# A change to a kernel

A Trainium2 kernel in Tile. Each change is traced through the code before it is run; then its result is given, and at the end why.

## The inputs

From the reference program:

~~~python
D_MODEL = 1024
BATCH = 1
SEQ = 512
DEPTH = 2
GRID_W = 64
CTX_LEN = 256
N_EVEN = (DEPTH + 1) // 2
N_ODD = DEPTH // 2
EPS = 1e-6
ML_HEADS = 4
ML_DK = 64
ML_DV = 128
ML_CHUNK = 64
SC_WIDTH = D_MODEL // 2
CONV_K = 3
HYB_SIZES = (ML_HEADS * ML_DK, ML_HEADS * ML_DK, ML_HEADS * ML_DV, ML_HEADS * ML_DV, 4 * ML_HEADS, SC_WIDTH, SC_WIDTH, SC_WIDTH)
HYB_IN = sum(HYB_SIZES)
HYB_OUT = ML_HEADS * ML_DV + SC_WIDTH
ATT_HEADS = 16
KV_HEADS = 4
HEAD_DIM = 64
ATT_IN = (ATT_HEADS + 2 * KV_HEADS) * HEAD_DIM
Q_BLOCK = 128
ROPE_THETA = 10000.0
MLP_HIDDEN = 4 * D_MODEL
MEM_LEN = 256
ROPE_THETA_2 = 500000.0
MLA_HEADS = 8
MLA_NOPE = 64
MLA_ROPE = 32
MLA_V = 64
MLA_Q_LORA = 384
MLA_KV_LORA = 256
DIFF_HEADS = 8
DIFF_D = 64
DIFF_ROT = DIFF_D // 4
MEM_HEADS = 4
MEM_HD = 128
N_BRANCH = 3
D_FF = 4 * D_MODEL
DEEPNORM_ALPHA = (2 * DEPTH) ** 0.25
DEEPNORM_BETA = (8 * DEPTH) ** -0.25
LN_EPS = 1e-5
MLA_OUT = MLA_HEADS * MLA_V
DIFF_QK = DIFF_HEADS * 2 * DIFF_D
def setup_inputs(seed=0):
    out = dict(first_inputs(seed))
    for name, value in second_inputs(seed + 1).items():
        if name != "x":
            out[name + "_2"] = value
    return out
def setup_inputs(seed=0):
    import zlib
    import numpy as np
    out = dict(_drawn_inputs(seed))
    spreads = {}
    factors = {'mlstm_norm_g': 5.931,
     'q_norm_g': 8.0,
     'k_norm_g': 8.0,
     'b_gate_2': 8.0,
     'mla_q_norm_2': 8.0,
     'mla_kv_norm_2': 8.0,
     'mla_w_uq_2': 3.527,
     'diff_lambda_2': 5.394,
     'diff_subln_2': 8.0}
    for name, (base, spread) in spreads.items():
        noise = np.random.default_rng([zlib.crc32(name.encode()), seed]).standard_normal(out[name].shape)
        drawn = base * np.exp(spread * noise) if base else spread * noise
        out[name] = __import__('jax').numpy.asarray(drawn.astype(out[name].dtype))
    for name, factor in factors.items():
        out[name] = (out[name] * factor).astype(out[name].dtype)
    return out
~~~

## The kernel

This version passes the check below. Parts that the changes do not touch are left out, as marked.

~~~python
import math
from contextlib import ExitStack
import numpy as np
import concourse.bass as bass
import concourse.tile as tile
from concourse import mybir
F32 = mybir.dt.float32
F32R = mybir.dt.float32r
I32 = mybir.dt.int32
AF = mybir.ActivationFunctionType
ALU = mybir.AluOpType
AX = mybir.AxisListType
PSUM = bass.MemoryType.PSUM
DRAM = bass.MemoryType.DRAM
P = 128
T = 512
TC = 256
TA = T + TC
KB = 8
# ... lines 20 to 30 left out
    def add(name, src, sub, rows, cols):
        kb = (rows[1] - rows[0]) // P
        t[name] = (kb, len(cols), lambda i: _tiles(sub(i[src])[rows[0]:rows[1]][:, cols]))
# ... lines 34 to 51 left out
        for kk in range(2):
            add(f"hv{half}_{kk}", h, l(0), (kk * 512, (kk + 1) * 512), cols)
    for j in range(4):
        for nm, o in (("ho", 1024), ("hgb", 1552), ("hgc", 2064), ("hu", 2576)):
# ... lines 56 to 99 left out
CHUNKS = _chunk_table()
# ... lines 101 to 108 left out
def _vec_table():
# ... lines 110 to 118 left out
        for nm in ("ln1_g", "ln1_b", "ln2_g", "ln2_b"):
# ... lines 120 to 122 left out
    def rows(i, k):
# ... lines 124 to 148 left out
        for pr in range(2):
# ... lines 150 to 185 left out
    for n, (kb, c, f) in CHUNKS.items():
# ... lines 187 to 255 left out
    def __init__(self, X, H, a, b, key, v=0):
        self.X, self.H, self.sl, self.n, self.key, self.v = X, H, slice(a, b), b - a, key, v
    def act(self):
        return self.H[0][:, :, self.sl], self.H[1][:, :, self.sl]
class Kern:
    RAW, SPL = 4, 3
    POOL_LO = 3
# ... lines 263 to 269 left out
        self.done = set()
# ... lines 271 to 274 left out
    def pool(self, es, name, bufs=1, space=None, side=None):
# ... lines 276 to 281 left out
    def t(self, pool, shape, dt=F32, tag=None, bufs=None):
        self.n += 1
        kw = {}
        if bufs is not None:
            kw["bufs"] = bufs
        return pool.tile(shape, dt, tag=tag or f"t{self.n}", name=f"{tag or 't'}_{self.n}", **kw)
    def mm(self, out, lhsT, rhs, start=True, stop=True):
        self.npe += 1
        self.last = self.nc.tensor.matmul(out, lhsT=lhsT, rhs=rhs, start=start, stop=stop, skip_group_check=True)
    def tp(self, out, in_, ident):
# ... lines 292 to 298 left out
    def cs(self, name, a=0, b=None, rows=P):
        o = CST_OFF[name]
        b = CONSTS[name].shape[1] if b is None else b
        return self.cst[:rows, o + a:o + b]
    def split(self, hi, lo, src, eng=None, add=None):
        nc = self.nc
        if add is None:
            nc.scalar.copy(out=hi, in_=src)
            (eng or nc.vector).tensor_tensor(out=lo, in0=src, in1=hi.bitcast(F32), op=ALU.subtract)
        else:
            nc.scalar.activation(out=hi, in_=src, func=AF.Identity, bias=add)
            nc.vector.scalar_tensor_tensor(out=lo, in0=src, scalar=add, in1=hi.bitcast(F32), op0=ALU.add, op1=ALU.subtract)
    def _dma(self, k):
        n = self.order[k]
        kb, c, _ = CHUNKS[n]
# ... lines 314 to 317 left out
    def _split(self, k):
        n = self.order[k]
        kb, c, _ = CHUNKS[n]
# ... lines 321 to 331 left out
        eng = self.nc.gpsimd if self.POOL_LO and self.nsplit % self.POOL_LO == 0 else self.nc.vector
# ... lines 333 to 346 left out
    def weight(self, name):
        assert self.order[self.pos] == name, (self.order[self.pos], name)
        to = self.pos + 1
        seen = 0
        while to < len(self.order) and seen < 1:
            seen += not self.order[to].startswith("ada")
            to += 1
        self.ahead(max(to, self.spos))
        w = self.spl.pop(self.pos)
        self.pos += 1
        return w
    def ada(self, name):
        nc = self.nc
        w = self.weight(name)[0]
        L, j = int(name[3]), int(name.split("_")[1])
        for v in range(2):
# ... lines 363 to 365 left out
            nc.vector.scalar_tensor_tensor(out=junk, in0=w[:, :1024], scalar=0.5, in1=self.sc[:, v, :], op0=ALU.mult, op1=ALU.mult, accum_out=self.mods[:, L, v, j:j + 1])
    def ada_end(self, L, c0, c1):
        for v in range(2):
            if v == 1 and L == 1:
                c1 = min(c1, 2)
            s = slice(8 * c0, 8 * c1)
# ... lines 372 to 376 left out
    def gemm(self, outs, w, c0, n, acts, ks, start=True, stop=True):
        hi, lo = w[0], w[1]
        for i, (kw, ka) in enumerate(ks):
            a, z = start and i == 0, stop and i == len(ks) - 1
            wh, wl = hi[:, kw, c0:c0 + n], lo[:, kw, c0:c0 + n]
            for o, (ah, al) in zip(outs, acts):
                self.mm(o, wh, ah[:, ka, :], start=a, stop=False)
            for o, (ah, al) in zip(outs, acts):
                self.mm(o, wh, al[:, ka, :], start=False, stop=False)
            for o, (ah, al) in zip(outs, acts):
                self.mm(o, wl, ah[:, ka, :], start=False, stop=z)
            yield 3 * C512 * sum(ah.shape[2] for ah, _ in acts) / 512
    def gemm_tok(self, out, ws, act, tsl, k0s, start=True, stop=True):
        ah, al = act
        nw = len(ws)
        for i, (w, k0) in enumerate(zip(ws, k0s)):
            for kw in range(w[2]):
                a = start and i == 0 and kw == 0
                z = stop and i == nw - 1 and kw == w[2] - 1
                self.mm(out, ah[:, k0 + kw, tsl], w[0][:, kw, :], start=a, stop=False)
                self.mm(out, ah[:, k0 + kw, tsl], w[1][:, kw, :], start=False, stop=False)
                self.mm(out, al[:, k0 + kw, tsl], w[0][:, kw, :], start=False, stop=z)
                yield 3 * C512 * w[3] / 512
    @staticmethod
    def run(g):
        for _ in g:
            pass
    def weave(self, A, G, ratio):
        cost = [0.0, 0.0]
        gens = [A, G]
        blocked = [None, None]
        alive = [True, True]
        while any(alive):
            if blocked[0] in self.done:
                blocked[0] = None
            if blocked[1] in self.done:
                blocked[1] = None
            want = 0 if cost[0] * ratio <= cost[1] else 1
            for who in (want, 1 - want):
                if alive[who] and blocked[who] is None:
                    break
            else:
                raise RuntimeError(f"stuck {blocked} {alive}")
            try:
                r = next(gens[who])
                if isinstance(r, tuple):
                    if r[1] not in self.done:
                        blocked[who] = r[1]
                else:
                    cost[who] += r
# ... lines 427 to 445 stand in the diff
        for j in range(tt // P):
            self.mm(ps[:, w * j:w * (j + 1)], acc[:, j * P:(j + 1) * P], ind)
    def meanvar(self, ps, n, d, eps):
        v = self.t(self.sm, [P, 32], F32, tag="var", bufs=2)[:, :n]
        self.nc.vector.tensor_scalar(out=v, in0=ps, scalar1=1.0 / d, scalar2=eps, op0=ALU.mult, op1=ALU.add)
        return v
    def bcast(self, ps, r, n):
        for j in range(n):
            self.mm(ps[:, j * P:(j + 1) * P], r[:, j:j + 1].to_broadcast([P, P]), self.cs("ident"))
    def tmp(self, wk, n, tag="tmp", bufs=4):
        return self.t(wk, [P, T], tag=tag, bufs=bufs)[:, :n]
    def rms_stats(self, s, pp, wk):
        nc = self.nc
        acc = self.tmp(wk, s.n, "acc", 2)
        for b in range(KB):
            if b == 0:
                nc.scalar.activation(out=acc, in_=s.X[:, b, s.sl], func=AF.Square)
            else:
                q = self.tmp(wk, s.n)
                nc.scalar.activation(out=q, in_=s.X[:, b, s.sl], func=AF.Square)
                nc.vector.tensor_tensor(out=acc, in0=acc, in1=q, op=ALU.add)
        st = self.t(pp, [P, 512], tag="st", bufs=2)
        self.colsum(st, acc, s.n)
        return self.rsqrt(self.meanvar(st[:, :s.n // P], s.n // P, 1024, 1e-6), s.n // P)
    def rms_apply(self, s, r, A, B, pp, wk):
        bc = self.t(pp, [P, 512], tag="st", bufs=2)
        self.bcast(bc, r, s.n // P)
        for b in range(KB):
            x = self.tmp(wk, s.n)
            self.nc.vector.scalar_tensor_tensor(out=x, in0=s.X[:, b, s.sl], scalar=A[:, b:b + 1], in1=bc[:, :s.n], op0=ALU.mult, op1=ALU.mult)
            self.split(s.H[0][:, b, s.sl], s.H[1][:, b, s.sl], x, add=B[:, b:b + 1])
    def rms_cols(self, wk, L, which):
        A = self.t(wk, [P, 2, 8], tag="A")
        c = 24 * which
        for v in range(2):
            if v == 1 and L == 1 and which:
                continue
            self.nc.vector.scalar_tensor_tensor(out=A[:, v, :], in0=self.mods[:, L, v, c + 8:c + 16], scalar=1.0, in1=self.vec(f"n{which + 1}g{L}", 0, 8), op0=ALU.add, op1=ALU.mult)
        return [(A[:, v, :], self.mods[:, L, v, c:c + 8]) for v in range(2)]
    def ln_part(self, s, g, b_, pp, wk, out=None):
# ... lines 486 to 491 left out
        st = self.t(pp, [P, 512], tag="st", bufs=2)
        self.colsum(st, acc, n)
        mu = self.meanvar(st[:, :n // P], n // P, 1024, 0.0)
        bc = self.t(pp, [P, 512], tag="st", bufs=2)
        self.bcast(bc, mu, n // P)
        acc2 = self.tmp(wk, n, "acc", 2)
        for b in range(KB):
            x = X[:, b, s.sl]
            nc.vector.tensor_tensor(out=x, in0=x, in1=bc[:, :n], op=ALU.subtract)
            q = acc2 if b == 0 else self.tmp(wk, n)
            nc.scalar.activation(out=q, in_=x, func=AF.Square)
            if b:
                nc.vector.tensor_tensor(out=acc2, in0=acc2, in1=q, op=ALU.add)
        st = self.t(pp, [P, 512], tag="st", bufs=2)
        self.colsum(st, acc2, n)
        r = self.rsqrt(self.meanvar(st[:, :n // P], n // P, 1024, 1e-5), n // P)
        bc = self.t(pp, [P, 512], tag="st", bufs=2)
        self.bcast(bc, r, n // P)
        for b in range(KB):
            x = X[:, b, s.sl]
            y = self.tmp(wk, n)
            nc.vector.scalar_tensor_tensor(out=y, in0=x, scalar=g[:, b:b + 1], in1=bc[:, :n], op0=ALU.mult, op1=ALU.mult)
            nc.vector.tensor_scalar(out=x, in0=y, scalar1=b_[:, b:b + 1], scalar2=None, op0=ALU.add)
            if out is None:
                self.split(s.H[0][:, b, s.sl], s.H[1][:, b, s.sl], x)
            elif b % 4 == 3:
                nc.sync.dma_start(out=out[:, b - 3:b + 1, s.sl], in_=X[:, b - 3:b + 1, s.sl])
    def block(self, w, c0, ks, streams, src, pp):
        outs = [self.t(pp, [P, 512], tag="p" + s.key, bufs=self.mmb[s.key])[:, :s.n] for s in streams]
        self.run(self.gemm(outs, w, c0, P, [src(s) for s in streams], ks))
        return list(zip(streams, outs))
    def proj8(self, name, ks, src, full, parts, pp, evac, after):
        for n in range(4):
            for s, o in self.block(self.weight(f"{name}{n}"), 0, ks, full, src, pp):
# ... lines 526 to 532 left out
    def mlp(self, n1, n2, L, full, parts, pp, wk, nk, evac, after, mid=None):
# ... lines 534 to 538 left out
        def up(e, j, w, streams):
            for s, o in self.block(w, 0, ks8, streams, Stream.act, pp):
                hh, hl = hid[e][s.key]
# ... lines 542 to 578 left out
        self.sm = self.pool(ctx, "small")
# ... lines 580 to 590 left out
        self.H = tuple(self.t(Hp, [P, KB, T], F32R, tag=f"H{x}") for x in "hl")
# ... lines 592 to 610 left out
    def layer0(self, es, er):
        nc = self.nc
        Hx, Hc = self.H, self.Hc
        bgp = self.bgp = self.pool(es, "bg")
        self.sc = self.t(bgp, [P, 2, 1024], tag="sc")
        with ExitStack() as e1:
# ... lines 617 to 621 left out
            C = self.t(sp, [P, KB, TC], tag="ctx")
            X = self.t(sp, [P, KB, T], tag="x")
# ... lines 624 to 641 left out
            S = (Stream(C, Hc, 0, TC, "c", 1), Stream(X, Hx, 0, T, "x", 0))
# ... lines 643 to 674 left out
        X = self.X = self.t(xc, [P, KB, T], tag="X")
        C = self.C = self.t(xc, [P, KB, TC], tag="C")
        nc.sync.dma_start(out=C, in_=self.a["ctxT"])
        nc.sync.dma_start(out=X, in_=self.a["xT"])
        S = (Stream(C, Hc, 0, TC, "c", 1), Stream(X, Hx, 0, T, "x", 0))
        nk = self.pool(es, "nrm")
        pp = self.pool(es, "ps1", bufs=2, space=PSUM)
# ... lines 682 to 703 left out
    def mixer(self, es, Hx, Hc):
        nc = self.nc
        pm = self.pool(es, "mix")
        pp = self.pool(es, "psm", bufs=2, space=PSUM)
# ... lines 708 to 714 left out
        gp = self.t(rp, [P, 6, 4, 36], tag="gp")
# ... lines 716 to 722 left out
        ident = self.cs("ident")
        ks = [(i, i) for i in range(KB)]
# ... lines 725 to 731 left out
        for nm, dst, sc in (("hq", q, 0.125), ("hk", k, 1.0)):
# ... lines 733 to 740 left out
        for half in range(2):
            ws = [self.weight(f"hv{half}_0"), self.weight(f"hv{half}_1")]
            for i, (act, sl) in enumerate(tok):
# ... lines 744 to 748 left out
                if half == 0:
                    tp = self.t(pp, [P, 512], tag="ms")
# ... lines 751 to 796 left out
    def mlstm(self, es, e_rows, rp, pm, pp, q, kz, va, ktm, gp, og):
        nc = self.nc
        ident, rev, negi = self.cs("ident"), self.cs("rev"), self.cs("negi")
        R = 36
        row = lambda tag: self.t(rp, [R, TA], tag=tag)
        A_, B_, C_, D_, E_, M_ = (row("r" + c) for c in "abcdem")
        def rows(dst, kind, bias):
# ... lines 804 to 842 left out
        qs = (A_, M_, C_, E_, B_)
# ... lines 844 to 864 left out
        st = self.t(pm, [P, 2, 5, 2, 129], tag="st")
# ... lines 866 to 882 left out
        def fin(c, hs):
            sq = self.t(pm, [P, P], tag="sqj", bufs=1)
            ss = self.t(self.sm, [P, 4], tag="ss", bufs=2)
            for h in range(4):
                nc.scalar.activation(out=sq, in_=hs[:, h, :], func=AF.Square, accum_out=ss[:, h:h + 1])
            r = self.rsqrt(self.meanvar(ss, 4, 128, 1e-6), 4)
            nc.gpsimd.tensor_tensor(out=hs, in0=hs, in1=r.rearrange("p (h o) -> p h o", o=1).to_broadcast([P, 4, P]), op=ALU.mult)
            yield 1
            ps = self.t(pp, [P, 512], tag="ms")
            for h in range(4):
                self.tp(ps[:, h * P:(h + 1) * P], hs[:, h, :], ident)
            ov = og[:, :, c * P:(c + 1) * P]
            nc.vector.tensor_tensor(out=ov, in0=ps.rearrange("p (h n) -> p h n", h=4), in1=ov, op=ALU.mult)
            yield 1
        pend = None
        for c in range(6):
            S = self.t(pp, [P, 512], tag="S", bufs=1)
# ... lines 900 to 904 left out
            for d in range(2):
# ... lines 906 to 908 left out
                mask = self.cs(("maskf", "maskb")[d]).rearrange("p (o n) -> p o n", o=1).to_broadcast([P, 4, P])
# ... lines 910 to 928 left out
                nm = self.t(pp, [P, 2, 512], tag="nm", bufs=1)
                for h in range(4):
                    pr, i = h // 2, h % 2
# ... lines 932 to 954 left out
    def softmax(self, S, out, scale, ssum):
        nc = self.nc
        nm = self.t(self.sm, [P, 2], tag="nm", bufs=4)
        nc.vector.tensor_reduce(out=nm[:, 0:1], in_=S, axis=AX.XY if len(S.shape) == 3 else AX.X, op=ALU.max, negate=True)
        b = nm[:, 0:1]
        if scale != 1.0:
            nc.vector.tensor_scalar(out=nm[:, 1:2], in0=b, scalar1=scale, scalar2=None, op0=ALU.mult)
            b = nm[:, 1:2]
        nc.scalar.activation(out=out, in_=S, func=AF.Exp, bias=b, scale=scale, accum_out=ssum)
    def transposed(self, pp, src, n, hi, lo):
        ps = self.t(pp, [P, 512], tag="t")
        for i in range(n):
            self.tp(ps[:, i * P:(i + 1) * P], src[:, i * P:(i + 1) * P], self.cs("ident"))
        self.split(hi, lo, ps[:, :n * P].rearrange("p (a b) -> p a b", a=n))
# ... lines 969 to 974 left out
    def rope(self, wk, ps, n, cos, sin, mask, dst):
        nc = self.nc
        t1 = self.t(wk, [P, T], tag="rp1", bufs=1)[:n]
        t2 = self.t(wk, [P, T], tag="rp2", bufs=1)[:n]
        nc.vector.stream_shuffle(out=t2, in_=ps, mask=mask)
        nc.vector.tensor_tensor(out=t1, in0=ps, in1=cos, op=ALU.mult)
        nc.gpsimd.tensor_tensor(out=t2, in0=t2, in1=sin, op=ALU.mult)
        nc.vector.tensor_tensor(out=dst, in0=t1, in1=t2, op=ALU.add)
    def layer1_kv(self, ea):
        nc = self.nc
        Hx, Hc = self.H, self.Hc
        kv = self.pool(ea, "kv")
        K2 = self.K2 = self.t(kv, [P, 4, TA], F32R, tag="K2")
        K3 = self.K3 = self.t(kv, [P, 4, TA], F32R, tag="K3")
        V = self.V = self.t(kv, [P, 6, 4, P], F32R, tag="V")
        tab = self.tab = self.t(kv, [P, 2, T], tag="tab")
        g8 = self.g8 = self.t(kv, [P, 1], tag="g8")
        nc.sync.dma_start(out=tab, in_=self.a["axial"])
        nc.vector.tensor_scalar(out=g8, in0=self.vec("qg"), scalar1=0.125, scalar2=None, op0=ALU.mult)
        mask = [i ^ 16 for i in range(32)]
        if True:
            with ExitStack() as e1:
                xp = self.pool(e1, "xin1")
                pp = self.pool(e1, "psk", bufs=2, space=PSUM)
                self.more(e1, 1, "ak", "av")
                self.mark("l1 kv")
                kfs = []
                ws = [self.weight(f"ak{j}") for j in range(2)]
                wv = [self.weight(f"av{j}") for j in range(2)]
                for j in range(2):
                    kfs.append((self.t(xp, [P, TA], tag="kf", bufs=2), self.t(xp, [P, TA], tag="ksq", bufs=2)))
                def kproj(j, act, d):
                    o = self.t(pp, [P, 512], tag="px")[:, :d.stop - d.start]
                    self.run(self.gemm([o], ws[j], 0, P, [act], [(k, k) for k in range(KB)]))
                    nc.scalar.copy(out=kfs[j][0][:, d], in_=o)
                    nc.scalar.activation(out=kfs[j][1][:, d], in_=o, func=AF.Square)
                def vproj(i):
                    act, sl = tok[i]
                    o = self.t(pp, [P, 512], tag="px")
                    self.run(self.gemm_tok(o[:, :256], wv, act, sl, [0, 4]))
                    o4 = o[:, :256].rearrange("p (h d) -> p h d", h=4)
                    self.split(V[:, i, :, 0:64], V[:, i, :, 64:128], o4)
                tok = [(Hc, slice(0, P)), (Hc, slice(P, 2 * P))] + [(Hx, slice(i * P, (i + 1) * P)) for i in range(4)]
                for j in range(2):
                    kproj(j, Hc, slice(0, TC))
                vproj(0)
                vproj(1)
                for j in range(2):
                    kproj(j, Hx, slice(TC, TA))
                def kprep(j):
                    kf, sq = kfs[j]
                    st = self.t(pp, [P, 512], tag="st", bufs=2)
                    self.colsum(st, sq, TA, self.cs("ind2"))
                    r = self.rsqrt(self.meanvar(st[:, :12], 12, 64, 1e-6), 12)
                    bc = [self.t(pp, [P, 512], tag="st", bufs=2), self.t(pp, [P, 512], tag="bc", bufs=1)]
                    rx = self.t(xp, [P, 12, 64], tag="rx", bufs=1)
                    nc.scalar.copy(out=rx, in_=r.rearrange("p (h o) -> p h o", o=1).to_broadcast([P, 12, 64]))
                    yield
                    for i in range(6):
                        b = bc[i >= 2]
                        i0 = i if i < 2 else i - 2
                        self.mm(b[:, i0 * P:(i0 + 1) * P], rx[:, 2 * i:2 * i + 2, :].rearrange("p h o -> p (h o)"), self.cs("ident"))
                    kg = self.vec("kg")
                    nc.vector.scalar_tensor_tensor(out=kf[:, :TC], in0=kf[:, :TC], scalar=kg, in1=bc[0][:, :TC], op0=ALU.mult, op1=ALU.mult)
                    nc.vector.scalar_tensor_tensor(out=kf[:, TC:], in0=kf[:, TC:], scalar=kg, in1=bc[1], op0=ALU.mult, op1=ALU.mult)
                    self.rope(xp, kf[:, TC:], P, tab[:, 0, :], tab[:, 1, :], mask, kf[:, TC:])
                    for i in range(2):
                        s, hd = slice(64 * i, 64 * i + 64), 2 * j + i
                        o_ = slice(64 - 64 * i, 128 - 64 * i)
                        nc.scalar.copy(out=K2[s, hd, :], in_=kf[s, :])
                        nc.scalar.copy(out=K2[o_, hd, :], in_=kf[s, :])
                        for d, e in ((s, nc.vector), (o_, nc.gpsimd)):
                            e.tensor_tensor(out=K3[d, hd, :], in0=kf[s, :], in1=K2[s, hd, :].bitcast(F32), op=ALU.subtract)
                    yield
                gens = [kprep(0), kprep(1)]
                for i in range(2, 6):
                    vproj(i)
                    next(gens[(i - 2) // 2])
    def layer1_att(self, ea):
        nc = self.nc
        Hx, K2, K3, V, tab, g8 = self.H, self.K2, self.K3, self.V, self.tab, self.g8
        mask = [i ^ 16 for i in range(32)]
        if True:
            op = self.pool(ea, "o1")
            O = (self.t(op, [P, KB, T], F32R, tag="Oh"), self.t(op, [P, KB, T], F32R, tag="Ol"))
# ... lines 1060 to 1167 stand in the diff
        X = self.X = self.t(xp, [P, KB, T], tag="X")
        nc.sync.dma_start(out=X, in_=self.xd)
        with ExitStack() as e2:
            nk = self.pool(e2, "nrm1")
            pp = self.pool(e2, "ps2", bufs=6, space=PSUM)
            self.more(e2, 3, "aout")
            AB = self.rms_cols(self.cp, 1, 1)
            full = [Stream(X, Hx, 0, T, "x")]
            parts = [Stream(X, Hx, 0, 256, "x"), Stream(X, Hx, 256, 512, "x")]
# ... lines 1177 to 1182 stand in the diff
    def layer1_mlp(self, es):
        nc = self.nc
        X, H = self.X, self.H
        with self.er1:
            pp = self.pool(es, "ps3", bufs=6, space=PSUM)
            wk = self.pool(es, "mlp1")
            self.more(es, 3, "f1_1", "f2_1")
            full = [Stream(X, H, 0, T, "x")]
            parts = [Stream(X, H, 0, 256, "x"), Stream(X, H, 256, 512, "x")]
            def after(s):
                for b in range(KB):
                    self.split(H[0][:, b, s.sl], H[1][:, b, s.sl], X[:, b, s.sl])
            self.mlp("f1", "f2", 1, full, parts, pp, wk, wk, lambda s, n, o, e: self.res1(s, n, o, 40), after, mid=self.second_tables)
            if self.stop == "l1":
                nc.sync.dma_start(out=self.a["out"], in_=X)
    def stack_q(self, q, src):
        nc = self.nc
        for i in range(2):
            s, o_ = slice(64 * i, 64 * i + 64), slice(64 - 64 * i, 128 - 64 * i)
            nc.scalar.copy(out=q[s, i, :], in_=src[s, :])
            nc.vector.tensor_tensor(out=q[o_, i, :], in0=src[s, :], in1=q[s, i, :].bitcast(F32), op=ALU.subtract)
    def second_tables(self):
        nc = self.nc
        with ExitStack() as es:
            wk = self.pool(es, "tab")
            pi = self.t(wk, [P, T], I32, tag="pi")
            pf = self.t(wk, [P, T], tag="pf")
            a = self.t(wk, [P, T], tag="a")
            kk = self.t(wk, [P, T], tag="kk")
            u = self.t(wk, [P, T], tag="u")
            o = self.t(wk, [P, 4, T], tag="o")
            nc.sync.dma_start(out=pi, in_=self.a["pos"].to_broadcast([P, T]))
# ... lines 1215 to 1217 left out
            c2 = float(np.float32(1.9340515136718750e-03))
            c3 = 2 * math.pi - c1 - c2
            ts = nc.vector.tensor_scalar
            for i in range(2):
                ts(out=a, in0=pf, scalar1=self.cs("inv", 2 * i, 2 * i + 1), scalar2=None, op0=ALU.mult)
                ts(out=kk, in0=a, scalar1=1.0 / (2 * math.pi), scalar2=None, op0=ALU.mult)
                ts(out=kk, in0=kk, scalar1=magic, scalar2=None, op0=ALU.add)
                ts(out=kk, in0=kk, scalar1=-magic, scalar2=None, op0=ALU.add)
                for c in (c1, c2, c3):
                    nc.vector.scalar_tensor_tensor(out=a, in0=kk, scalar=-c, in1=a, op0=ALU.mult, op1=ALU.add)
                for ph in range(2):
                    if ph == 1:
                        ts(out=a, in0=a, scalar1=math.pi / 2, scalar2=None, op0=ALU.add)
                    for sgn, op in ((1.0, ALU.is_gt), (-1.0, ALU.is_lt)):
                        ts(out=u, in0=a, scalar1=sgn * math.pi, scalar2=-sgn * 2 * math.pi, op0=op, op1=ALU.mult)
                        nc.vector.tensor_tensor(out=a, in0=a, in1=u, op=ALU.add)
                    ts(out=u, in0=a, scalar1=3.1415925, scalar2=-3.1415925, op0=ALU.min, op1=ALU.max)
                    nc.scalar.activation(out=o[:, 2 * i + 1 - ph, :], in_=u, func=AF.Sin)
                ts(out=o[:, 2 * i + 1, :], in0=o[:, 2 * i + 1, :], scalar1=self.cs("inv", 2 * i + 1, 2 * i + 2), scalar2=None, op0=ALU.mult)
            ts(out=o[:, 2, :], in0=o[:, 2, :], scalar1=self.cs("inv", 4, 5), scalar2=self.cs("inv", 5, 6), op0=ALU.mult, op1=ALU.add)
            nc.sync.dma_start(out=self.tabs, in_=o)
    def second(self, L):
        nc = self.nc
        H = self.H
        ks = [(k, k) for k in range(KB)]
        with ExitStack() as es:
            with ExitStack() as ep:
                pp = self.pool(ep, "pss", bufs=2, space=PSUM)
                newO = lambda p: [self.t(p, [P, 4, T], F32R, tag=f"O{x}") for x in "hl"]
                er = ep.enter_context(ExitStack())
                with ExitStack() as e1:
                    mp = self.pool(e1, "mla")
                    self.mark(f"s{L} mla proj")
                    st = self.mla_proj(L, mp, pp)
# ... lines 1252 to 1255 left out
                    G = self.gate_pre(L, 0, mg, pp)
                    with ExitStack() as e2:
                        ap = self.pool(e2, "mlaa")
                        self.mark(f"s{L} mla att")
                        self.weave(self.mla_att(L, st, ap, pp, O_mla), G, 0.5)
# ... lines 1261 to 1279 left out
            X = self.t(mgp, [P, KB, T], tag="mg")
# ... lines 1281 to 1283 left out
            with ExitStack() as ep:
# ... lines 1285 to 1291 left out
                def evac(s, n, o, e=0):
                    x = X[:, n, s.sl]
                    if e == 0:
                        nc.vector.scalar_tensor_tensor(out=x, in0=x, scalar=ALPHA, in1=o, op0=ALU.mult, op1=ALU.add)
                    else:
                        nc.vector.tensor_tensor(out=x, in0=o, in1=x, op=ALU.add)
# ... lines 1298 to 1302 left out
    def mla_proj(self, L, mp, pp):
        nc = self.nc
        H = self.H
# ... lines 1306 to 1308 left out
        K = [[self.t(mp, [P, T], F32R, tag=f"K{v}{x}") for x in "hl"] for v in range(4)]
        V = self.t(mp, [P, 4, 8, P], F32R, tag="V")
        with ExitStack() as es:
# ... lines 1312 to 1314 left out
            tab = self.t(cp, [P, 2, T], tag="tab")
# ... lines 1316 to 1321 left out
            mask = [i ^ 16 for i in range(32)]
            accs = {}
            def proj(j, w=None, sl=slice(0, T)):
                w = w or self.weight(f"c{L}_{j}")
                o = self.t(pp, [P, 512], tag="px")[:, :sl.stop - sl.start]
                self.run(self.gemm([o], w, 0, P, [tuple(h[:, :, sl] for h in H)], [(k, k) for k in range(KB)]))
                nc.scalar.copy(out=cf[:, j, sl], in_=o)
                which = j >= 3
                if j in (0, 3):
                    if sl.start == 0:
                        accs[which] = self.t(cp, [P, T], tag="acc", bufs=2)
                    nc.scalar.activation(out=accs[which][:, sl], in_=o, func=AF.Square)
                else:
                    s = self.t(cp, [P, T], tag="rp2", bufs=1)[:, sl]
                    nc.scalar.activation(out=s, in_=o, func=AF.Square)
                    nc.vector.tensor_tensor(out=accs[which][:, sl], in0=accs[which][:, sl], in1=s, op=ALU.add)
            def stat(which):
                st = self.t(pp, [P, 512], tag="t")
                self.colsum(st, accs[which], T)
                return self.rsqrt(self.meanvar(st[:, :4], 4, 256 if which else 384, 1e-6), 4)
            def apply(which, r):
                bc = self.t(pp, [P, 512], tag="t")
# ... lines 1344 to 1361 left out
            rows = {0: 64, 1: 0, 2: 96, 3: 32}
# ... lines 1363 to 1392 left out
    def mla_att(self, L, st, ap, pp, O):
        nc = self.nc
        qn, qp, kn, K, V = st
        Q = [[self.t(ap, [P, T], F32R, tag=f"Q{e}{x}") for x in "hl"] for e in range(2)]
        scale = 96 ** -0.5
        todo = {}
        add = lambda i, f: todo.setdefault(i, []).append(f)
        pt, os_, ot = {}, {}, {}
# ... lines 1401 to 1407 left out
        def tr(i, Pm):
            u = i % 4
            if u % 2 == 0:
                pt[i // 2] = [self.t(ap, [P, 4, 256], F32R, tag=f"pt{x}", bufs=2) for x in "hl"]
            us = slice((u % 2) * P, (u % 2) * P + P)
            self.transposed(pp, Pm, 4, pt[i // 2][0][:, :, us], pt[i // 2][1][:, :, us])
        def av(i):
            h, u = i // 4, i % 4
            if u == 1:
                os_[0] = self.t(pp, [P, 512], tag="o", bufs=1)
            o = os_[0][:, (u // 2) * 256:(u // 2) * 256 + 256]
            for kb in range(4):
                for x in range(2):
                    self.mm(o, V[:, kb, h, :], pt[i // 2][x][:, kb, :], start=kb == 0 and x == 0, stop=kb == 3 and x == 1)
            del pt[i // 2]
        def fin(i):
            h = i // 4
            o = os_[0]
            tp = self.t(ap, [64, T], tag="otmp", bufs=1)
            nc.scalar.copy(out=tp, in_=o[64:128, :])
            e = h % 2
            if e == 0:
                ot[0] = self.t(ap, [P, T], tag="ot", bufs=1)
            nc.vector.tensor_tensor(out=ot[0][64 * e:64 * e + 64, :], in0=o[0:64, :], in1=tp, op=ALU.add)
            if e == 1:
                self.split(O[0][:, h // 2, :], O[1][:, h // 2, :], ot[0])
        prep(0)
        n = 32
        for i in range(n + 4):
            if i < n:
                h, u = i // 4, i % 4
                v, e = h % 4, h % 2
                S = self.t(pp, [P, 512], tag="s", bufs=3)
                us = slice(u * P, (u + 1) * P)
# ... lines 1442 to 1444 left out
                Pm = self.t(ap, [P, T], tag="P", bufs=3)
                ss = self.t(self.sm, [P, 1], tag="ssum", bufs=4)
# ... lines 1447 to 1481 left out
    def branch(self, L, b, Os, mg, pp, wk, M=None):
        nc = self.nc
        for q in range(4):
            ts = []
# ... lines 1486 to 1524 left out
        scale = 128 ** -0.5
        todo = {}
        add = lambda i, f: todo.setdefault(i, []).append(f)
        pt, os_ = {}, {}
        def tr(i, Pm):
            pt[i] = [self.t(mp, [P, 2, 256], F32R, tag=f"pt{x}", bufs=2) for x in "hl"]
            ps = self.t(pp, [P, 512], tag="t")
            for kb in range(2):
                for u in range(2):
                    self.tp(ps[:, (2 * kb + u) * P:(2 * kb + u + 1) * P], Pm[:, u, kb * P:(kb + 1) * P], self.cs("ident"))
            self.split(pt[i][0].rearrange("p a b -> p (a b)"), pt[i][1].rearrange("p a b -> p (a b)"), ps)
        def av(i):
            h, pr = i // 2, i % 2
            if pr == 0:
                os_[0] = self.t(pp, [P, 512], tag="o", bufs=1)
            o = os_[0][:, pr * 256:pr * 256 + 256]
            for kb in range(2):
                vs = slice(kb * 512 + h * P, kb * 512 + (h + 1) * P)
                self.mm(o, Vm[0][:, vs], pt[i][0][:, kb, :], start=kb == 0, stop=False)
                self.mm(o, Vm[0][:, vs], pt[i][1][:, kb, :], start=False, stop=False)
                self.mm(o, Vm[1][:, vs], pt[i][0][:, kb, :], start=False, stop=kb == 1)
            if pr == 1:
                self.split(O[0][:, h, :], O[1][:, h, :], os_[0])
            del pt[i]
# ... lines 1549 to 1579 left out
        ks = [(k, k) for k in range(KB)]
        mask = [i ^ 8 if i < 16 else i for i in range(32)]
# ... lines 1582 to 1635 left out
        scale = 0.125
        todo = {}
        add = lambda i, f: todo.setdefault(i, []).append(f)
        pt, os_, on = {}, {}, {}
        def tr(i, Pm):
            u = i % 4
            if u % 2 == 0:
                pt[i // 2] = [self.t(ap, [P, 4, 256], F32R, tag=f"pt{x}", bufs=2) for x in "hl"]
            us = slice((u % 2) * P, (u % 2) * P + P)
            self.transposed(pp, Pm, 4, pt[i // 2][0][:, :, us], pt[i // 2][1][:, :, us])
# ... lines 1646 to 1664 left out
        def stat(h):
            st = self.t(pp, [P, 512], tag="t")
            self.colsum(st, on[h][1], T)
            on[h].append(self.rsqrt(self.meanvar(st[:, :4], 4, 128, 1e-5), 4))
        def fin(h):
            ot, sq, r = on.pop(h)
            bc = self.t(pp, [P, 512], tag="t")
            self.bcast(bc, r, 4)
            nc.vector.scalar_tensor_tensor(out=ot, in0=ot, scalar=sg, in1=bc, op0=ALU.mult, op1=ALU.mult)
            O = self.O_diff[h // 4]
            self.split(O[0][:, h % 4, :], O[1][:, h % 4, :], ot)
# ... lines 1676 to 1736 left out
~~~

## The check

Each version is built for the chip and then run in the instruction-level simulator with its race detector on. The run must end, and the outputs must be finite and agree with the reference within bounds. A version can fail by a data race, a semaphore race, a deadlock, NaN or inf, wrong values, a read of memory that it has not written, or a refusal by the build. The simulator fills memory that was never written with NaN and refuses most reads of bytes that still belong to an earlier tile. Tile gives a tile its slot at its first write; tiles of one tag take their slots in the order in which the code first writes them, while other ready work may be reordered; a deadlock over slots is found when the kernel is built.

## Change 1, to the kernel above

~~~diff
--- before.py
+++ after.py
@@ -427,19 +427,29 @@
             except StopIteration:
                 alive[who] = False
     def rsqrt(self, v, n, rows=P):
+        y, ops = self.rsqrt_ops(v, n, rows)
+        for f in ops:
+            f()
+        return y
+    def rsqrt_ops(self, v, n, rows=P):
         nc = self.nc
         i = self.t(self.sm, [P, 32], I32, tag="rsi", bufs=2)[:rows, :n]
         y = self.t(self.sm, [P, 32], F32, tag="rsy", bufs=4)[:rows, :n]
         h = self.t(self.sm, [P, 32], F32, tag="rsh", bufs=2)[:rows, :n]
         q = self.t(self.sm, [P, 32], F32, tag="rsq", bufs=2)[:rows, :n]
-        nc.vector.tensor_scalar(out=i, in0=v.bitcast(I32), scalar1=1, scalar2=None, op0=ALU.logical_shift_right)
-        nc.vector.tensor_scalar(out=y.bitcast(I32), in0=i, scalar1=-1.0, scalar2=float(0x5F3759DF), op0=ALU.mult, op1=ALU.add)
-        nc.vector.tensor_scalar(out=h, in0=v, scalar1=-0.5, scalar2=None, op0=ALU.mult)
+        ts = nc.vector.tensor_scalar
+        ops = [
+            lambda: ts(out=i, in0=v.bitcast(I32), scalar1=1, scalar2=None, op0=ALU.logical_shift_right),
+            lambda: ts(out=y.bitcast(I32), in0=i, scalar1=-1.0, scalar2=float(0x5F3759DF), op0=ALU.mult, op1=ALU.add),
+            lambda: ts(out=h, in0=v, scalar1=-0.5, scalar2=None, op0=ALU.mult),
+        ]
         for _ in range(3):
-            nc.vector.tensor_tensor(out=q, in0=y, in1=y, op=ALU.mult)
-            nc.vector.tensor_tensor(out=q, in0=q, in1=h, op=ALU.mult)
-            nc.vector.scalar_tensor_tensor(out=y, in0=q, scalar=1.5, in1=y, op0=ALU.add, op1=ALU.mult)
-        return y
+            ops += [
+                lambda: nc.vector.tensor_tensor(out=q, in0=y, in1=y, op=ALU.mult),
+                lambda: nc.vector.tensor_tensor(out=q, in0=q, in1=h, op=ALU.mult),
+                lambda: nc.vector.scalar_tensor_tensor(out=y, in0=q, scalar=1.5, in1=y, op0=ALU.add, op1=ALU.mult),
+            ]
+        return y, ops
     def colsum(self, ps, acc, tt, ind=None):
         ind = self.ones if ind is None else ind
         w = ind.shape[1]
@@ -1060,108 +1070,8 @@
             with ExitStack() as e2:
                 ap = self.pool(e2, "att1")
                 pp = self.pool(e2, "psa", bufs=2, space=PSUM)
-                q2 = {}
-                def qproj(b):
-                    w = self.weight(f"aq{b}")
-                    o = self.t(pp, [P, 512], tag="px", bufs=1)
-                    for c in self.gemm([o], w, 0, P, [Hx], [(k, k) for k in range(KB)]):
-                        yield c
-                    qf = self.t(ap, [P, T], tag="qf", bufs=2)
-                    sq = self.t(ap, [P, T], tag="rp1", bufs=1)
-                    nc.scalar.copy(out=qf, in_=o)
-                    nc.scalar.activation(out=sq, in_=o, func=AF.Square)
-                    q2[b] = (qf, sq)
-                def qstat(b):
-                    qf, sq = q2[b]
-                    st = self.t(pp, [P, 512], tag="px", bufs=1)
-                    self.colsum(st, sq, T, self.cs("ind2"))
-                    r = self.rsqrt(self.meanvar(st[:, :8], 8, 64, 1e-6), 8)
-                    rx = self.t(ap, [P, T], tag="rp2", bufs=1).rearrange("p (h o) -> p h o", o=64)
-                    nc.scalar.copy(out=rx, in_=r.rearrange("p (h o) -> p h o", o=1).to_broadcast([P, 8, 64]))
-                    q2[b] = (qf, rx)
-                    yield 1
-                def qfin(b):
-                    qf, r = q2[b]
-                    bc = self.t(pp, [P, 512], tag="px", bufs=1)
-                    for i in range(4):
-                        self.mm(bc[:, i * P:(i + 1) * P], r[:, 2 * i:2 * i + 2, :].rearrange("p h o -> p (h o)"), self.cs("ident"))
-                    nc.vector.scalar_tensor_tensor(out=qf, in0=qf, scalar=g8, in1=bc, op0=ALU.mult, op1=ALU.mult)
-                    self.rope(ap, qf, P, tab[:, 0, :], tab[:, 1, :], mask, qf)
-                    yield 1
-                    if b >= 2:
-                        yield ("need", f"a{b - 2}")
-                    q = self.t(ap, [P, 2, T], F32R, tag="q2", bufs=2)
-                    self.stack_q(q, qf)
-                    q2[b] = q
-                    self.done.add(f"q{b}")
-                def G():
-                    for b in range(8):
-                        yield from qproj(b)
-                        yield from qstat(b)
-                        yield from qfin(b)
-                def A():
-                    todo = {}
-                    add = lambda i, f: todo.setdefault(i, []).append(f)
-                    units = [(b, hh, u) for b in range(8) for hh in range(2) for u in range(4)]
-                    pt, ot, os_ = {}, {}, {}
-                    def tr(i, Pm):
-                        b, hh, u = units[i]
-                        pr = (i // 2)
-                        if u % 2 == 0:
-                            pt[pr] = [[self.t(ap, [P, 3, 256], F32R, tag=f"pt{x}", bufs=4) for x in "hl"] for _ in range(2)]
-                        us = slice((u % 2) * P, (u % 2) * P + P)
-                        for hf in range(2):
-                            self.transposed(pp, Pm[:, hf * 384:hf * 384 + 384], 3, pt[pr][hf][0][:, :, us], pt[pr][hf][1][:, :, us])
-                    def av(i):
-                        b, hh, u = units[i]
-                        pr = i // 2
-                        if u == 1:
-                            os_[0] = self.t(pp, [P, 512], tag="o", bufs=1)
-                        o = os_[0][:, (u // 2) * 256:(u // 2) * 256 + 256]
-                        for kb in range(6):
-                            for x in range(2):
-                                self.mm(o, V[:, kb, b // 2, :], pt[pr][kb // 3][x][:, kb % 3, :], start=kb == 0 and x == 0, stop=kb == 5 and x == 1)
-                        del pt[pr]
-                    def fin(i):
-                        b, hh, u = units[i]
-                        o = os_[0]
-                        tp = self.t(ap, [64, T], tag="otmp", bufs=1)
-                        nc.scalar.copy(out=tp, in_=o[64:128, :])
-                        if hh == 0:
-                            ot[0] = self.t(ap, [P, T], tag="ot", bufs=1)
-                        nc.vector.tensor_tensor(out=ot[0][64 * hh:64 * hh + 64, :], in0=o[0:64, :], in1=tp, op=ALU.add)
-                        if hh == 1:
-                            self.split(O[0][:, b, :], O[1][:, b, :], ot[0])
-                    n = len(units)
-                    for i in range(n + 4):
-                        if i < n:
-                            b, hh, u = units[i]
-                            if hh == 0 and u == 0:
-                                yield ("need", f"q{b}")
-                            S = self.t(pp, [P, 2, 512], tag="s")
-                            for kk in range(2):
-                                ks = slice(kk * 384, kk * 384 + 384)
-                                qs = q2[b][:, hh, u * P:(u + 1) * P]
-                                self.mm(S[:, kk, :384], qs, K2[:, b // 2, ks], start=True, stop=False)
-                                self.mm(S[:, kk, :384], qs, K3[:, b // 2, ks], start=False, stop=True)
-                            Pm = self.t(ap, [P, TA], tag="P", bufs=3)
-                            ss = self.t(self.sm, [P, 1], tag="ssum", bufs=4)
-                            self.softmax(S[:, :, :384], Pm.rearrange("p (a b) -> p a b", a=2), 1.0, ss)
-                            nc.vector.reciprocal(out=ss, in_=ss)
-                            nc.gpsimd.tensor_tensor(out=Pm, in0=Pm, in1=ss.to_broadcast(list(Pm.shape)), op=ALU.mult)
-                            add(i + 2, lambda i=i, Pm=Pm: tr(i, Pm))
-                            if u % 2 == 1:
-                                add(i + 3, lambda i=i: av(i))
-                            if u == 3:
-                                add(i + 3, lambda i=i: fin(i))
-                                if hh == 1:
-                                    self.done.add(f"a{b}")
-                            yield 0.7
-                        for f in todo.pop(i, []):
-                            f()
-                            yield 1.0
                 self.mark("l1 att")
-                self.weave(A(), G(), 0.6)
+                self.att1(ap, pp, O)
         self.O1 = O
         xp = self.er1 = ExitStack()
         xp = self.pool(self.er1, "xmid", side="right")
@@ -1177,6 +1087,168 @@
             self.mark("aout")
             self.proj8("aout", [(k, k) for k in range(KB)], lambda s: tuple(o_[:, :, s.sl] for o_ in O), full, parts, pp, lambda s, n, o: self.res1(s, n, o, 16),
                        lambda s: self.rms_apply(s, self.rms_stats(s, pp, nk), *AB[0], pp, nk))
+    def att1(self, ap, pp, O):
+        nc = self.nc
+        Hx, K2, K3, V, tab, g8 = self.H, self.K2, self.K3, self.V, self.tab, self.g8
+        mask = [i ^ 16 for i in range(32)]
+        ident = self.cs("ident")
+        N = 64
+        W, px, qf, sq, rx, t1, t2, Q = {}, {}, {}, {}, {}, {}, {}, {}
+        small = []
+        def proj(g, k):
+            if k == 0:
+                px[g] = self.t(pp, [P, 512], tag="px", bufs=1)
+            w = W[g]
+            ah, al = Hx
+            for x, (a, c) in enumerate(((w[0], ah), (w[0], al), (w[1], ah))):
+                self.mm(px[g], a[:, k, :P], c[:, k, :], start=k == 0 and x == 0, stop=k == KB - 1 and x == 2)
+        def evac(g):
+            qf[g] = self.t(ap, [P, T], tag="qf", bufs=2)
+            sq[g] = self.t(ap, [P, T], tag="rp1", bufs=1)
+            nc.scalar.copy(out=qf[g], in_=px[g])
+            nc.scalar.activation(out=sq[g], in_=px.pop(g), func=AF.Square)
+        def stat(g):
+            st = self.t(pp, [P, 512], tag="t")
+            self.colsum(st, sq.pop(g), T, self.cs("ind2"))
+            v = self.t(self.sm, [P, 32], F32, tag="var", bufs=2)[:, :8]
+            r, ops = self.rsqrt_ops(v, 8)
+            small.append(lambda: nc.vector.tensor_scalar(out=v, in0=st[:, :8], scalar1=1.0 / 64, scalar2=1e-6, op0=ALU.mult, op1=ALU.add))
+            small.extend(ops)
+            rx[g] = r
+        def spread(g):
+            r = rx[g]
+            rx[g] = self.t(ap, [P, T], tag="rp2", bufs=1)
+            nc.scalar.copy(out=rx[g].rearrange("p (h o) -> p h o", o=64), in_=r.rearrange("p (h o) -> p h o", o=1).to_broadcast([P, 8, 64]))
+        def scale(g):
+            bc = self.t(pp, [P, 512], tag="t")
+            r = rx.pop(g)
+            for i in range(4):
+                self.mm(bc[:, i * P:(i + 1) * P], r[:, i * P:(i + 1) * P], ident)
+            nc.vector.scalar_tensor_tensor(out=qf[g], in0=qf[g], scalar=g8, in1=bc, op0=ALU.mult, op1=ALU.mult)
+        def rope1(g):
+            t1[g] = self.t(ap, [P, T], tag="rp1", bufs=1)
+            t2[g] = self.t(ap, [P, T], tag="rp2", bufs=1)
+            nc.vector.stream_shuffle(out=t2[g], in_=qf[g], mask=mask)
+            nc.gpsimd.tensor_tensor(out=t2[g], in0=t2[g], in1=tab[:, 1, :], op=ALU.mult)
+        def rope2(g):
+            nc.vector.tensor_tensor(out=t1[g], in0=qf[g], in1=tab[:, 0, :], op=ALU.mult)
+        def rope3(g):
+            nc.gpsimd.tensor_tensor(out=qf[g], in0=t1.pop(g), in1=t2.pop(g), op=ALU.add)
+        def stack(g, i):
+            if i == 0:
+                Q[g] = self.t(ap, [P, 2, T], F32R, tag="q2", bufs=2)
+            q = Q[g]
+            s, o_ = slice(64 * i, 64 * i + 64), slice(64 - 64 * i, 128 - 64 * i)
+            nc.scalar.copy(out=q[s, i, :], in_=qf[g][s, :])
+            nc.vector.tensor_tensor(out=q[o_, i, :], in0=qf[g][s, :], in1=q[s, i, :].bitcast(F32), op=ALU.subtract)
+        def tick(n=1):
+            for f in small[:n]:
+                f()
+            del small[:n]
+        S, Pm, nm, ss, pt, os_, ot = {}, {}, {}, {}, {}, {}, {}
+        def scores(i):
+            b, u = i // 8, i % 4
+            S[i] = self.t(pp, [P, 2, 512], tag="s")
+            for kk in range(2):
+                ks = slice(kk * 384, kk * 384 + 384)
+                q = Q[b][:, i // 4 % 2, u * P:(u + 1) * P]
+                self.mm(S[i][:, kk, :384], q, K2[:, b // 2, ks], start=True, stop=False)
+                self.mm(S[i][:, kk, :384], q, K3[:, b // 2, ks], start=False, stop=True)
+        def rowmax(i):
+            nm[i] = self.t(self.sm, [P, 2], tag="nm", bufs=4)[:, 0:1]
+            nc.vector.tensor_reduce(out=nm[i], in_=S[i][:, :, :384], axis=AX.XY, op=ALU.max, negate=True)
+        def exp(i):
+            Pm[i] = self.t(ap, [P, TA], tag="P", bufs=3)
+            ss[i] = self.t(self.sm, [P, 1], tag="ssum", bufs=4)
+            nc.scalar.activation(out=Pm[i].rearrange("p (a b) -> p a b", a=2), in_=S.pop(i)[:, :, :384], func=AF.Exp, bias=nm.pop(i), scale=1.0, accum_out=ss[i])
+        def norm(i):
+            r = ss.pop(i)
+            nc.vector.reciprocal(out=r, in_=r)
+            nc.gpsimd.tensor_tensor(out=Pm[i], in0=Pm[i], in1=r.to_broadcast([P, TA]), op=ALU.mult)
+        def tr(i, hf):
+            if i % 2 == 0:
+                pt[i // 2, hf] = [self.t(ap, [P, 3, 256], F32R, tag=f"pt{x}", bufs=4) for x in "hl"]
+            us = slice((i % 2) * P, (i % 2) * P + P)
+            p = Pm[i] if hf == 0 else Pm.pop(i)
+            self.transposed(pp, p[:, hf * 384:hf * 384 + 384], 3, *(x[:, :, us] for x in pt[i // 2, hf]))
+        def av(p, hf):
+            b, h4 = p // 4, p // 2
+            if p % 2 == 0 and hf == 0:
+                os_[h4] = self.t(pp, [P, 512], tag="o", bufs=1)
+            o = os_[h4][:, (p % 2) * 256:(p % 2) * 256 + 256]
+            x2 = pt.pop((p, hf))
+            for kb in range(3):
+                for x in range(2):
+                    self.mm(o, V[:, 3 * hf + kb, b // 2, :], x2[x][:, kb, :], start=hf == 0 and kb == 0 and x == 0, stop=hf == 1 and kb == 2 and x == 1)
+        def fin(h4):
+            b, hh = h4 // 2, h4 % 2
+            o = os_.pop(h4)
+            tp = self.t(ap, [64, T], tag="otmp", bufs=1)
+            nc.scalar.copy(out=tp, in_=o[64:128, :])
+            if hh == 0:
+                ot[0] = self.t(ap, [P, T], tag="ot", bufs=1)
+            nc.vector.tensor_tensor(out=ot[0][64 * hh:64 * hh + 64, :], in0=o[0:64, :], in1=tp, op=ALU.add)
+        for g in range(2):
+            W[g] = self.weight(f"aq{g}")
+            for k in range(KB):
+                proj(g, k)
+            if g == 0:
+                evac(0)
+                stat(0)
+                tick(len(small))
+                spread(0)
+                scale(0)
+                rope1(0)
+                rope2(0)
+                rope3(0)
+                for i in range(2):
+                    stack(0, i)
+        W[2] = self.weight("aq2")
+        with self.tc.manual_schedule():
+            for i in range(N + 6):
+                b, u = i // 8, i % 8
+                g = b + 1
+                gq, gp = g < 8, g + 1 < 8
+                if i < N:
+                    scores(i)
+                if 0 <= i - 1 < N:
+                    norm(i - 1)
+                if i % 4 == 0 and 0 <= i // 4 - 2 < 16:
+                    fin(i // 4 - 2)
+                if i < N:
+                    rowmax(i)
+                if u == 0 and gq:
+                    evac(g)
+                tick()
+                for hf in range(2):
+                    if 0 <= i - 2 < N:
+                        tr(i - 2, hf)
+                    tick()
+                if i < N:
+                    exp(i)
+                if u == 4 and b:
+                    self.split(O[0][:, b - 1, :], O[1][:, b - 1, :], ot[0], eng=nc.gpsimd)
+                if gp:
+                    proj(g + 1, u)
+                if gq and u == 0:
+                    stat(g)
+                if gq and u == 4:
+                    tick(len(small))
+                    spread(g)
+                if 0 <= i - 4 < N:
+                    av((i - 4) // 2, i % 2)
+                if gq and u == 4:
+                    scale(g)
+                if gq and u == 5:
+                    rope1(g)
+                    rope2(g)
+                if gq and u == 6:
+                    rope3(g)
+                    stack(g, 0)
+                    stack(g, 1)
+                if u == 2 and g + 2 < 8:
+                    W[g + 2] = self.weight(f"aq{g + 2}")
+                tick()
     def res1(self, s, n, o, c):
         x = s.X[:, n, s.sl]
         self.nc.vector.scalar_tensor_tensor(out=x, in0=o, scalar=self.mods[:, 1, 0, c + n:c + n + 1], in1=x, op0=ALU.mult, op1=ALU.add)
~~~

### Trace

1. The hunks in order.
 - `rsqrt` becomes a wrapper over `rsqrt_ops`, which calls `tile()` for `rsi`, `rsy`, `rsh` and `rsq` and returns 12 closures.
 - `layer1_att` loses `qproj`/`qstat`/`qfin`, `A`, `G` and the `weave` call. It gains `self.att1(ap, pp, O)`.
 - `att1` is new. SBUF tags: `qf`, `rp1`, `rp2`, `q2`, `P`, `ptl`/`pth`, `otmp`, `ot`. PSUM tags: `px`, `t`, `s`, `o`. Small tags: `var`, `nm`, `ssum`, `rs*`. It runs 70 trips under `self.tc.manual_schedule()`.

2. `rsqrt_ops`: can a late closure see the wrong variable? The closures capture `i`, `y`, `h`, `q`, `v`, `ts` and `nc`, and none is rebound in that function. The `for _` loop variable is unused inside. The 3 opening operations and 3×3 Newton operations match the removed lines in order and operands. `rsqrt` runs them at once, so other callers get the same instruction stream.

3. `stat(g)`: who writes `v` before the first shift? `small.append(... out=v, in0=st[:, :8] ...)` goes ahead of `small.extend(ops)`, so the queue holds 13 entries in producer order. The constants 1/64 and 1e-6 equal the former `meanvar(st[:, :8], 8, 64, 1e-6)`. `stat(0)` is followed by `tick(len(small))`, which empties it.

4. In the loop, does `spread(g)` read a finished `r`? `stat(g)` runs at u=0 with only the closing `tick()` after it: 1 entry. Each of u=1, 2, 3 has four ticks: 12. The total is 13 by the end of u=3. At u=4, `tick(len(small))` drains anything left before `spread`. No entry reads `st` after u=0, because the entry that reads it is the first one.

5. PSUM banks: `px` 1, `t` 2 (pool default), `s` two banks × 2 = 4, `o` 1. That is 8, and the removed code used the same four tags at the same counts. The `st` and `bc` tiles moved from `px` to `t`. Could `t` jam? At u=0 the order is two transposes, then `st`. `st` is read by the closing tick, before the next trip's transposes are written. At u=4, `bc` is written and read within `scale`. Each `t` tile's readers come before the second later `t` writer in program order.

6. `px` with one slot: `evac(g)` at u=0 reads `px[g]`, and `proj(g + 1, u)` follows in the same trip and first writes the next `px` tile. Trip i=0 evacuates `px[1]`, filled before the loop; block 0 fills `px[2]` over u=0..7; trip 8 evacuates it. At b=5, group 7 is filled; at b=6, `evac(7)` runs and `gp` is false. The accumulation starts at k=0, x=0 and stops at k=7, x=2. Other start flags between those trips fall in other banks, so the zero-region rule stated in the Trainium skill's PSUM page (a starting matmul clears the bits of its whole bank) does not break this open group.

7. `o`: `av((i - 4) // 2, i % 2)` gives i=4 → (0,0), i=5 → (0,1), i=6 → (1,0), i=7 → (1,1). The group for pair 0 ends with `stop` at hf=1, kb=2, x=1 before pair 1 starts in the other 256 columns. The second start clears bits but leaves pair 0's data, which is complete. `fin(0)` at i=8 comes before `av(2, 0)` in that trip, so the sole slot is read before it is rewritten. Last: `av(31, 1)` at i=67, `fin(15)` at i=68, and the range reaches 69.

8. `pt`, 4 slots per tag: pair p is made at i=2p+2 and completed by `tr(2p+1, hf)` at i=2p+3. It is used at 2p+4 and 2p+5. Pair p+2 is first written at 2p+6. Two pairs × two halves fill 4 slots. The shape [P,3,128] of the sliced destination matches `n=3` in `transposed`. V block `3 * hf + kb` matches columns `hf*384`, and `p // 4` is the right head pair, since 8 units make 4 pairs.

9. `P`, 3 slots: `exp(i)` comes after `tr(i - 2, hf)` for both halves. `norm(i - 1)` comes after `exp(i - 1)` and before `tr` reads it one trip later. `Pm.pop` happens only at hf=1. `s`, 2 slots: `scores(i)` needs the slot of S[i-2], whose last reader is `exp(i - 2)`, two trips earlier. `nm` writes column 0 and only that column is read as the bias.

10. The single-slot `rp1` and `rp2`: `rp1` holds `sq` (evac to `stat`, u=0), then `t1` (`rope2` u=5 to `rope3` u=6), and next `sq` in the following block. `rp2` holds the spread copy (u=4, read by `scale`) and then `t2` (u=5 to 6). In the prologue the same order holds. Nothing crosses.

11. `q2`, 2 slots: Q[g] is written at u=6 of block g-1 while Q[g-1] is in use. Its slot belonged to Q[g-2], whose last `scores` was trip 8(g-1)-1. `scores(8g)` comes after `stack(g, 1)`. `stack` repeats `stack_q`'s two lines with matching start partitions on both Vector inputs. The `yield ("need", ...)` gates are gone, and this fixed order replaces both of them.

12. Output: `fin(2b-1)` is at trip 8b+4, and the `O` split at `u == 4 and b` follows within that trip; b=8 gives i=68, so O block 7 is written. `eng=nc.gpsimd` subtracts `ot[0]` and `hi`, both in SBUF, so the rule that GpSimd cannot touch PSUM, which the Trainium skill's PSUM page gives, is not breached. `rope3` on gpsimd likewise reads SBUF tiles only. The next `ot` is first written at 8b+8, after the split.

13. Weights: `SPL` is 3 and `weight` prepares one beyond the one returned. `W[2]` prepares aq3, in aq0's slot if slots rotate, and `proj(0)` is already emitted. Trip 2 takes aq3 and prepares aq4 over aq1, whose products are emitted too. Trip 10 takes aq4 and prepares aq5 over aq2, finished at trip 7. `aq7` is taken at b=4, used at b=5. Names come in order 0 to 7. `ahead`, the raw DMA depth and the slot lines are left out.

14. `self.tc.manual_schedule()` is not explained in any printed line, and `self.tc` is set in lines left out. If program order is kept, steps 4 to 13 show each slot that they trace freed by earlier instructions, so no slot cycle appears among those. SBUF tags and sizes equal those removed, so space does not grow.

15. Weighing: no fault was found. The riskiest access is the deferred read of `st` and the later read of `r`; `tick(len(small))` before `spread(g)`, with 13 entries already drained, closes it. The remaining risk is the unseen manual schedule combined with the weight prefetch, which would show as a deadlock or a refusal. The forecast is that the version passes.

Verdict before the run: it passes the check (chance of passing: 77 in 100).

### Result

The version passed the check.

## Why change 1 passed

A near version read memory that it had not written, or went out of bounds:

~~~text
RuntimeError: Attempt to read data for sbuf tensor ot_1597_9827 (id: 1167) accessed memory that's potentially conflicting with
  - ot_1511_9485 (line 287, 
~~~

From that version to this one:

~~~diff
--- before.py
+++ after.py
@@ -1227,6 +1227,6 @@
                 if i < N:
                     exp(i)
-                if u == 0 and 0 <= b - 2 < 8:
-                    self.split(O[0][:, b - 2, :], O[1][:, b - 2, :], ot[0], eng=nc.gpsimd)
+                if u == 4 and b:
+                    self.split(O[0][:, b - 1, :], O[1][:, b - 1, :], ot[0], eng=nc.gpsimd)
                 if gp:
                     proj(g + 1, u)
~~~

The place most easily broken is the one-slot tile `ot`. Even heads rebind it: `if hh == 0:` makes a new `ot[0]` and fills partitions 0 to 63; the odd head fills 64 to 127. `fin` runs at `i % 4 == 0` with h4 = i // 4 - 2. For b=1, `fin(1)` runs at trip 12, and `if u == 4 and b:` splits later in that trip, with both halves written. `fin(2)` makes the next tile at trip 16.

The near version split at `u == 0` with `b - 2`, first at trip 16. There `fin(2)` comes earlier in the trip, so `ot[0]` is already the new tile, with only partitions 0 to 63 written. The split reads all 128; the upper half still holds the previous tile. The message names exactly such a pair, a read of `ot_1597_9827` conflicting with `ot_1511_9485`; that these are the tiles of trips 16 and 8 is likely. The rule, that most reads of bytes that still belong to an earlier tile are refused, comes from the check's text, and the message shows it for this read.

By count, not run: with `range(N + 6)` ending at trip 69, the near condition would reach b=9 only at trip 72, so O block 7 would stay unwritten. The passing line reaches it at trip 68.

The trace in hindsight. The forecast was right. Step 12 decided it: `fin(2b-1)` at trip 8b+4, the split later in that trip, the next `ot` at 8b+8, and block 7 at trip 68 all recount correctly. Step 15 named the deferred read of `st` as riskiest, whereas the near run broke at `ot`, which step 12 had already closed. Steps 13 and 14 rested on left-out lines (`ahead`, slot rotation, `manual_schedule()`); the result settles their doubts about deadlock or refusal for this build and for the simulator, not for the chip.

To carry over. When a hand-written schedule moves the consumer of a tile that is filled in two halves and rebound under one dictionary key, check by trip number that the consumer comes after the second half is written and before the next rebinding, and that the loop's last trips still reach the final block.
